# A change to a kernel

A Trainium2 kernel in Tile. Each change is traced through the code before it is run; then its result is given, and at the end why.

## The inputs

From the reference program:

~~~python
D_MODEL = 2048
BATCH = 1
SEQ = 256
DEPTH = 1
LRU_WIDTH = D_MODEL
LRU_HEADS = 16
LRU_HEAD_DIM = LRU_WIDTH // LRU_HEADS
CONV_W = 4
LRU_C = 8.0
HEAD_DIM = 128
N_Q_HEADS = 16
N_KV_HEADS = 4
GQA_GROUP = N_Q_HEADS // N_KV_HEADS
WINDOW = 128
ATTN_WIDTH = N_Q_HEADS * HEAD_DIM
KV_WIDTH = N_KV_HEADS * HEAD_DIM
N_BRANCHES = 2
C_IN = 2 * LRU_WIDTH + ATTN_WIDTH + 2 * KV_WIDTH + N_BRANCHES * D_MODEL
SPLITS = tuple(np.cumsum([LRU_WIDTH, LRU_WIDTH, ATTN_WIDTH, KV_WIDTH, KV_WIDTH]).tolist())
FFN_HIDDEN = int(math.ceil(8 * D_MODEL / 3 / 256) * 256)
N_MOD = 6
EPS = 1e-6
kernel_name = "hybrid_rglru_swa_sink_adaln_block"
_drawn_inputs = setup_inputs
def setup_inputs(seed: int = 0) -> dict:
    key = jax.random.key(seed)
    ks = jax.random.split(key, 24)
    f32 = jnp.float32
    def nrm(k, shape, scale):
        return jax.random.normal(k, shape, f32) * scale
    a0 = jax.random.uniform(ks[11], (DEPTH, LRU_WIDTH), f32, 0.9, 0.999)
    p0 = a0 ** (1.0 / LRU_C)
    lru_lambda = jnp.log(p0) - jnp.log1p(-p0)
    return {
        "x": nrm(ks[0], (BATCH, SEQ, D_MODEL), 1.0),
        "c": nrm(ks[1], (BATCH, D_MODEL), 1.0),
        "ada_w": nrm(ks[2], (DEPTH, D_MODEL, N_MOD * D_MODEL), D_MODEL ** -0.5),
        "ada_b": nrm(ks[3], (DEPTH, N_MOD * D_MODEL), 0.01),
        "norm1_g": 1.0 + nrm(ks[4], (DEPTH, D_MODEL), 0.02),
        "w_in": nrm(ks[5], (DEPTH, D_MODEL, C_IN), D_MODEL ** -0.5),
        "b_in": nrm(ks[6], (DEPTH, C_IN), 0.01),
        "conv_w": nrm(ks[7], (DEPTH, CONV_W, LRU_WIDTH), CONV_W ** -0.5),
        "conv_b": nrm(ks[8], (DEPTH, LRU_WIDTH), 0.01),
        "lru_wa": nrm(ks[9], (DEPTH, LRU_HEADS, LRU_HEAD_DIM, LRU_HEAD_DIM), LRU_HEAD_DIM ** -0.5),
        "lru_ba": nrm(ks[10], (DEPTH, LRU_WIDTH), 0.01),
        "lru_wx": nrm(ks[12], (DEPTH, LRU_HEADS, LRU_HEAD_DIM, LRU_HEAD_DIM), LRU_HEAD_DIM ** -0.5),
        "lru_bx": nrm(ks[13], (DEPTH, LRU_WIDTH), 0.01),
        "lru_lambda": lru_lambda,
        "sinks": nrm(ks[14], (DEPTH, N_Q_HEADS), 0.5),
        "w_lru_out": nrm(ks[15], (DEPTH, LRU_WIDTH, D_MODEL), LRU_WIDTH ** -0.5),
        "w_attn_out": nrm(ks[16], (DEPTH, ATTN_WIDTH, D_MODEL), ATTN_WIDTH ** -0.5),
        "w_o": nrm(ks[17], (DEPTH, D_MODEL, D_MODEL), D_MODEL ** -0.5),
        "norm2_g": 1.0 + nrm(ks[18], (DEPTH, D_MODEL), 0.02),
        "w_ffn_in": nrm(ks[19], (DEPTH, D_MODEL, 2 * FFN_HIDDEN), D_MODEL ** -0.5),
        "w_ffn_out": nrm(ks[20], (DEPTH, FFN_HIDDEN, D_MODEL), FFN_HIDDEN ** -0.5),
        "final_g": 1.0 + nrm(ks[21], (D_MODEL,), 0.02),
    }
def setup_inputs(seed=0):
    import zlib
    import numpy as np
    out = dict(_drawn_inputs(seed))
    spreads = {}
    factors = {'ada_b': 2.782,
     'norm1_g': 4.259,
     'b_in': 4.816,
     'conv_b': 5.821,
     'lru_ba': 40.35,
     'lru_bx': 27.97,
     'sinks': 7.97,
     'norm2_g': 4.583,
     'final_g': 7.701}
    for name, (base, spread) in spreads.items():
        noise = np.random.default_rng([zlib.crc32(name.encode()), seed]).standard_normal(out[name].shape)
        drawn = base * np.exp(spread * noise) if base else spread * noise
        out[name] = __import__('jax').numpy.asarray(drawn.astype(out[name].dtype))
    for name, factor in factors.items():
        out[name] = (out[name] * factor).astype(out[name].dtype)
    return out
~~~

## The kernel

This version passes the check below. Parts that the changes do not touch are left out, as marked.

~~~python
import math
from contextlib import ExitStack
import concourse.bass as bass
import concourse.tile as tile
from concourse import mybir
from concourse.masks import make_identity
from concourse._compat import with_exitstack
F32 = mybir.dt.float32
F32R = mybir.dt.float32r
AF = mybir.ActivationFunctionType
ALU = mybir.AluOpType
AX = mybir.AxisListType
PSUM = bass.MemoryType.PSUM
P = 128
D = 2048
S = 256
NK = D // P
HID = 5632
NH = HID // P
EPS = 1e-6
NEG = -1.0e30
QK = 128 ** -0.5
CH = 1024
V_C, V_N1, V_N2 = 0, 16, 32
V_BIN = 48
V_CW = V_BIN + 88
V_CB = V_CW + 64
V_BA, V_BX, V_LAM = V_CB + 16, V_CB + 32, V_CB + 48
V_ADA = V_CB + 64
V_SINK = V_ADA + 96
NV = V_SINK + 16
SL_U, SL_LG, SL_Q, SL_K, SL_V, SL_GL, SL_GA = 0, 4, 8, 12, 13, 14, 18
ADA_T = (0, 1, 2, 3, 4)
PIECES = ((0, 3), (3, 7), (7, 11), (11, 16))
AHEAD, N_HI, N_LO, N_ADA, N_B4 = 6, 4, 3, 2, 23
SLACK = 1.5
T_PE, T_DVE, T_ACT, T_DMA = 2.62 / 1024, 1.13 / 1024, 0.95 / 1024, 1.46 / 1024
@with_exitstack
def hybrid_layer(
    ctx: ExitStack, tc, vecs, x_t, c_row, ada_t, ada_g, w_in, bv_row, lru_w, w_lru, w_att, w_o,
    w_f1, w_f2a, w_f2b, w_f2c, fg_row, out,
):
    nc = tc.nc
    ctx.enter_context(tc.manual_schedule())
    const = ctx.enter_context(tc.tile_pool(name="const", bufs=1))
    wp = ctx.enter_context(tc.tile_pool(name="wp", bufs=1))
    hp = ctx.enter_context(tc.tile_pool(name="hp", bufs=2))
    bp = ctx.enter_context(tc.tile_pool(name="bp", bufs=N_B4))
    ap_ = ctx.enter_context(tc.tile_pool(name="ap", bufs=1))
    sp = ctx.enter_context(tc.tile_pool(name="sp", bufs=2))
    ps_w = ctx.enter_context(tc.tile_pool(name="ps_w", bufs=4, space=PSUM))
    ps_m = ctx.enter_context(tc.tile_pool(name="ps_m", bufs=4, space=PSUM))
    dp = ctx.enter_context(tc.tile_pool(name="dp", bufs=1, space=bass.MemoryType.DRAM))
    used = {"b4": 0, "m": 0}
    room = {"b4": N_B4 - 1, "m": 4}
    def free(b4=0, m=0):
        used["b4"] -= b4
        used["m"] -= m
    def b4(name, dt=F32, shape=(4, S)):
        used["b4"] += 1
        return bp.tile([P, *shape], dt, tag="b4", name=name)
    def wtile(name):
        return ps_w.tile([P, 2, S], F32, tag="w", name=name)
    def mtile(name):
        used["m"] += 1
        return ps_m.tile([P, 512], F32, tag="m", name=name)
    def f32(ap):
        return ap.bitcast(F32)
    def rows(t):
        return slice(t * P, (t + 1) * P)
    c_ = [b4(f"c{i}", F32, (CH,)) for i in range(2)]
    for i in range(2):
        nc.sync.dma_start(c_[i][0:1, :], c_row[:, i * CH:(i + 1) * CH])
    vec = const.tile([P, NV], F32, name="vec")
    nc.sync.dma_start(vec, vecs)
    def load_x(name):
        ts = []
        for q in range(4):
            t = b4(f"{name}{q}")
            nc.sync.dma_start(t, x_t[:, 4 * q:4 * q + 4, :])
            ts.append(t)
        return ts
    xT = load_x("xT")
    ones = const.tile([P, P], F32, name="ones")
    nc.vector.memset(ones, 1.0)
    cact = const.tile([P, NK], F32, name="cact")
    nc.scalar.activation(cact, vec[:, V_C:V_C + NK], AF.Silu)
    crow = ap_.tile([P, D], F32, tag="pal", name="crow")
    for i in range(4):
        ps = mtile(f"c_ps{i}")
        nc.tensor.matmul(
            ps, lhsT=ones[0:1, :], rhs=c_[i // 2][0:1, (i % 2) * 512:(i % 2 + 1) * 512], start=True, stop=True
        )
        nc.scalar.activation(crow[:, i * 512:(i + 1) * 512], ps, AF.Silu)
    free(b4=2, m=4)
    ident = const.tile([P, P], F32, name="ident")
    make_identity(nc, ident)
    mask = const.tile([P, 256], F32, name="mask")
    nc.vector.memset(mask, 0.0)
    nc.gpsimd.affine_select(
        out=mask[:, 0:P], in_=mask[:, 0:P], compare_op=ALU.is_gt, fill=NEG, base=0,
        pattern=[[1, P]], channel_multiplier=-1,
    )
    nc.gpsimd.affine_select(
# ... lines 105 to 107 left out
    eps_t = const.tile([P, 1], F32, name="eps_t")
    nc.vector.memset(eps_t, EPS)
    clock = {"pe": 0.0, "dve": 0.0, "act": 0.0, "dma": 0.0}
    def charge(dve=0.0, act=0.0):
        clock["dve"] = max(clock["dve"], clock["pe"]) + dve
        clock["act"] = max(clock["act"], clock["pe"]) + act
    def load_time(cols):
        clock["dma"] = max(clock["dma"], clock["pe"]) + cols * T_DMA
        return clock["dma"] + 2
    posts = []
    sides = []
    def run_posts():
        for g in list(posts):
            try:
                charge(*next(g))
            except StopIteration:
                posts.remove(g)
    class Side:
        def __init__(self, gen, most=1):
            self.gen, self.most = gen, most
            self.cost = next(gen)
        def fits(self):
            c = self.cost
            return all(n == 0 or used[k] + n <= room[k] for k, n in zip(("b4", "m"), c[2:4])) and (len(c) < 5 or c[4]())
        def advance(self, force=False):
            if self.cost is None or not (force or self.fits()):
                return False
            charge(*self.cost[:2])
            self.cost = next(self.gen, None)
            return True
        def finish(self):
            while self.cost is not None:
                if not self.advance():
                    clock["pe"] += 1
    def run_sides(end):
        for s in sides:
            for _ in range(s.most):
                if s.cost is None:
                    break
                if max(clock["dve"], clock["pe"]) + s.cost[0] > end + SLACK:
                    if s.fits():
                        return
                    break
                if max(clock["act"], clock["pe"]) + s.cost[1] > end + SLACK or not s.advance():
                    break
    items = []
    live = {}
    at = {"load": 0, "hi": 0, "lo": 0}
    def do_load(i):
        src, cols = items[i][0], items[i][1]
        raw = wp.tile([P, CH], F32, tag="raw", name=f"raw{i}", bufs=AHEAD - 1)
        nc.sync.dma_start(raw[:, :cols], src)
        live[i] = [raw, None, None, load_time(cols)]
    def do_hi(i):
        cols, keep = items[i][1], items[i][4]
        if keep:
            hi = b4(f"hi{i}", F32R, (CH,))
        else:
            hi = wp.tile([P, CH], F32R, tag="hi", name=f"hi{i}", bufs=N_HI)
        nc.scalar.copy(hi[:, :cols], live[i][0][:, :cols])
        clock["act"] = max(clock["act"], live[i][3])
        charge(0, cols * T_ACT)
        live[i][1], live[i][3] = hi, clock["act"]
    def do_lo(i):
        cols, keep = items[i][1], items[i][4]
        if keep:
            lo = b4(f"lo{i}", F32R, (CH,))
        else:
            lo = wp.tile([P, CH], F32R, tag="lo", name=f"lo{i}", bufs=N_LO)
        raw, hi = live[i][0], live[i][1]
        nc.vector.tensor_tensor(lo[:, :cols], raw[:, :cols], f32(hi[:, :cols]), op=ALU.subtract)
        clock["dve"] = max(clock["dve"], live[i][3])
        charge(cols * T_DVE, 0)
        live[i][2], live[i][3] = lo, clock["dve"]
        live[i][0] = None
    def upto(what, fn, n):
        while at[what] < min(n, len(items)):
            fn(at[what])
            at[what] += 1
    def step(i):
        _, cols, mm, post, _, weight = items[i]
        run_posts()
        upto("load", do_load, i + AHEAD)
        upto("hi", do_hi, i + N_HI)
        upto("lo", do_lo, i + N_LO)
        _, hi, lo, t = live.pop(i)
        clock["pe"] = max(clock["pe"], t)
        end = clock["pe"] + cols * T_PE * weight
        mm(hi, lo)
        run_sides(end)
        clock["pe"] = end
        if post is not None:
            posts.append(post())
    def mm3(ps, l, r, start, stop):
        (lh, ll), (rh, rl) = l, r
        nc.tensor.matmul(ps, lhsT=lh, rhs=rh, start=start, stop=False, skip_group_check=True)
        nc.tensor.matmul(ps, lhsT=lh, rhs=rl, start=False, stop=False, skip_group_check=True)
        nc.tensor.matmul(ps, lhsT=ll, rhs=rh, start=False, stop=stop, skip_group_check=True)
    def add_slab(slab, name, act, k0, k1, post, in_rows=False, before=None):
        banks = []
        def products(a, b):
            def go(hi, lo):
                if a == k0:
                    if before is not None:
                        before()
                    banks.extend(wtile(f"{name}_{k0}_{i}") for i in range(2))
                for kt in range(a, b):
                    first, last = kt == k0, kt == k1 - 1
                    ah, al = act(kt)
                    c0 = (kt - a) * 512
                    if in_rows:
                        w = (hi[:, c0:c0 + 512], lo[:, c0:c0 + 512])
                        for t in range(2):
                            mm3(
                                banks[t].rearrange("p j n -> p (j n)"), (ah[:, rows(t)], al[:, rows(t)]), w, first, last
                            )
                    else:
                        for f in range(4):
                            cs = slice(c0 + f * P, c0 + (f + 1) * P)
                            mm3(
                                banks[f // 2][:, f % 2, :], (hi[:, cs], lo[:, cs]), (ah, al), first and f % 2 == 0, last
                            )
            return go
        for a in range(k0, k1, 2):
            b = min(a + 2, k1)
            items.append((
                slab[:, a * 512:b * 512], (b - a) * 512, products(a, b), (lambda: post(banks)) if b == k1 else None,
                False, 1,
            ))
    modc = const.tile([P, 6, NK], F32, name="modc")
    def ada_cols(todo, first=()):
        got = {}
        def fetch(i):
            if i < len(first):
                raws = first[i]
            elif i < len(todo):
                raw = wp.tile([P, D], F32, tag="araw", name=f"aw{todo[i][0]}_{todo[i][1]}", bufs=N_ADA)
                nc.sync.dma_start(raw, ada_t[ADA_T.index(todo[i][0]), todo[i][1]])
                raws = [raw]
            else:
                return
            got[i] = raws, load_time(D)
        yield 0, 0
        for i in range(N_ADA - 1):
            fetch(i)
        for i, (m, kt) in enumerate(todo):
            yield D * T_DVE + 0.1, 0, 0, 0, lambda: got[i][1] < clock["pe"] + 1.5
            fetch(i + N_ADA - 1)
            raws = got.pop(i)[0]
            v = V_ADA + m * NK + kt
            start, dst = vec[:, v:v + 1], modc[:, m, kt:kt + 1]
            n = D // len(raws)
            for j, r in enumerate(raws):
                nc.vector.tensor_tensor_reduce(
                    out=r, in0=r, in1=crow[:, j * n:(j + 1) * n], op0=ALU.mult, op1=ALU.add, scale=1.0,
                    scalar=start, accum_out=dst,
                )
                start = dst
            if m in (1, 4):
                g = (V_N1 if m == 1 else V_N2) + kt
                nc.vector.scalar_tensor_tensor(dst, dst, 1.0, vec[:, g:g + 1], op0=ALU.add, op1=ALU.mult)
            if m == 0:
                yield from modulated(kt)
    h_hi = hp.tile([P, NK, S], F32R, tag="h", name="h_hi")
    h_lo = hp.tile([P, NK, S], F32R, tag="h", name="h_lo")
    def hact(kt):
        while kt not in h_done:
            if not ada.advance():
                clock["pe"] += 1
        return h_hi[:, kt, :], h_lo[:, kt, :]
    normed = {}
    def x_norm(q, rx):
        nc.vector.tensor_tensor(xT[q], xT[q], rx.unsqueeze(1).broadcast_to([P, 4, S]), op=ALU.mult)
        normed[q] = True
    h_done = set()
    def modulated(kt):
        q = kt // 4
        if q not in normed:
            yield 1.13, 0
            x_norm(q, rx)
        yield 0, 0.9
        tj = sp.tile([P, S], F32, tag="t2", name=f"hx{kt}")
        nc.scalar.activation(
            tj, xT[q][:, kt % 4, :], AF.Identity, bias=modc[:, 0, kt:kt + 1], scale=modc[:, 1, kt:kt + 1],
        )
        nc.scalar.copy(h_hi[:, kt, :], tj)
        yield 0.33, 0
        nc.vector.tensor_tensor(h_lo[:, kt, :], tj, f32(h_hi[:, kt, :]), op=ALU.subtract)
        h_done.add(kt)
        if len(h_done) == NK:
            free(b4=4)
    START = [s + g for g in range(4) for s in (SL_U, SL_LG)] + [SL_K, SL_V] + list(range(SL_Q, SL_Q + 4))
    ready = set()
    acc = {}
    def start_post(i, s):
        def post(banks):
            if i == 0:
                acc[s] = b4(f"acc{s}")
            a = acc[s]
            if i > 0:
                for b in range(2):
                    a2 = a[:, 2 * b:2 * b + 2, :]
                    nc.vector.tensor_tensor(a2, banks[b], a2, op=ALU.add)
                yield 1.2, 0
            elif s == SL_V:
                for b in range(2):
                    nc.vector.tensor_tensor(
                        a[:, 2 * b:2 * b + 2, :], banks[b], bvb.rearrange("p (j n) -> p j n", n=S), op=ALU.add
                    )
                yield 1.2, 0
            else:
                for f in range(4):
                    v = V_BIN + 4 * s + f
                    nc.scalar.activation(a[:, f, :], banks[f // 2][:, f % 2, :], AF.Identity, bias=vec[:, v:v + 1])
                yield 0, 1.6
            if i == 0 and s == SL_V:
                free(b4=1)
            if i == len(PIECES) - 1:
                ready.add(s)
        return post
    def piece_ready(i):
        k0, k1 = PIECES[i]
        def before():
            if i == len(PIECES) - 1:
                sides[:0] = mix
        return before
    for i, (k0, k1) in enumerate(PIECES):
        for s in START:
            add_slab(
                w_in[s], f"wi{s}", hact, k0, k1, start_post(i, s), s == SL_V,
                piece_ready(i) if s == START[0] else None,
            )
    items[1], items[2] = items[2], items[1]
    bcs = {}
    def ada_rows():
        got = []
        def fetch(c):
            if c < NK:
                raw = wp.tile([P, D], F32, tag="araw", name=f"ag{c}", bufs=N_ADA)
                nc.sync.dma_start(raw, ada_g[c])
                got.append((raw, load_time(D)))
        yield 0, 0
        fetch(0)
        pa = ap_.tile([P, D], F32, tag="pal", name="pa")
        for kt in range(NK):
            yield D * T_DVE, 0, 0, 0, lambda: got[kt][1] < clock["pe"] + 1.5
            fetch(kt + 1)
            raw = got[kt][0]
            if kt == 0:
                nc.vector.tensor_scalar(pa, raw, cact[:, 0:1], None, op0=ALU.mult)
            else:
                nc.vector.scalar_tensor_tensor(pa, raw, cact[:, kt:kt + 1], pa, op0=ALU.mult, op1=ALU.add)
        for c in range(4):
            yield 0.6, 0
            b = V_ADA + 5 * NK + 4 * c
            dg = sp.tile([P, 4, P], F32, tag="t2", name=f"dg{c}")
            nc.vector.tensor_tensor(
                dg, ident.unsqueeze(1).broadcast_to([P, 4, P]), vec[:, b:b + 4].unsqueeze(2).broadcast_to([P, 4, P]),
                op=ALU.mult,
            )
            yield 0, 0, 0, 1
            pb = mtile(f"pb{c}")
            cs = slice(c * 512, (c + 1) * 512)
            nc.tensor.matmul(pb, lhsT=ones, rhs=pa[:, cs], start=True, stop=False)
            nc.tensor.matmul(pb, lhsT=ones, rhs=dg.rearrange("p j n -> p (j n)"), start=False, stop=True)
            yield 0, 0.55
            nc.scalar.copy(pa[:, cs], pb)
            free(m=1)
        bcs[5] = pa
    nsp = const.tile([P, NK], F32, name="nsp")
    psp = const.tile([P, NK], F32, name="psp")
    def decay(_):
        lam = vec[:, V_LAM:V_LAM + NK]
        e_ = sp.tile([P, NK], F32, tag="sm", name="e_")
        z_ = sp.tile([P, NK], F32, tag="sm2", name="z_")
        w_ = sp.tile([P, NK], F32, tag="sm3", name="w_")
# ... lines 384 to 386 left out
        yield 0, 1.5
        nc.scalar.activation(z_, z_, AF.Exp, scale=-1.0)
        yield 1, 0
        nc.vector.tensor_scalar(w_, z_, 2.0, None, op0=ALU.add)
        nc.vector.reciprocal(w_, w_)
        nc.vector.tensor_tensor(z_, z_, w_, op=ALU.mult)
        nc.vector.tensor_tensor(w_, z_, z_, op=ALU.mult)
        nc.vector.memset(nsp, 1.0 / 19.0)
        for n in (17, 15, 13, 11, 9, 7, 5, 3, 1):
            if n in (15, 9, 3):
                yield 1, 0
            nc.vector.tensor_tensor(nsp, nsp, w_, op=ALU.mult)
            nc.vector.tensor_scalar(nsp, nsp, 1.0 / n, None, op0=ALU.add)
        yield 1, 0
        nc.vector.tensor_tensor(nsp, nsp, z_, op=ALU.mult)
        nc.vector.tensor_scalar(e_, e_, 0.0, None, op0=ALU.max)
        nc.vector.scalar_tensor_tensor(psp, nsp, 2.0, e_, op0=ALU.mult, op1=ALU.add)
        nc.vector.tensor_scalar(nsp, psp, -8.0, None, op0=ALU.mult)
        nc.vector.tensor_scalar(psp, psp, 8.0, None, op0=ALU.mult)
        ready.add("decay")
    y_hi, y_lo = {}, {}
    def lru(g):
        yield 0, 0, 4, 0, lambda: {SL_U + g, SL_LG + g, "decay"} <= ready
        u, gate = acc[SL_U + g], acc[SL_LG + g]
        lw = b4(f"lw{g}", F32, (2, 4, P))
        uc, r, ig = b4(f"uc{g}"), b4(f"r{g}"), b4(f"ig{g}")
        nc.sync.dma_start(lw, lru_w[g])
        for j in range(4):
            if j % 2 == 0:
                yield 2.4, 0
            h = 4 * g + j
            cw = lambda k: vec[:, V_CW + 16 * k + h:V_CW + 16 * k + h + 1]
            nc.vector.tensor_scalar(
                uc[:, j, :], u[:, j, :], cw(3), vec[:, V_CB + h:V_CB + h + 1], op0=ALU.mult, op1=ALU.add
            )
            for k in range(3):
# ... lines 423 to 426 left out
        waiting = []
        def sigmoids():
            for ps, dst, i, vb in waiting:
                for j in range(2):
                    h = 4 * g + 2 * i + j
                    nc.scalar.activation(dst[:, 2 * i + j, :], ps[:, j, :], AF.Sigmoid, bias=vec[:, vb + h:vb + h + 1])
            waiting.clear()
            free(m=2)
        for i in range(2):
# ... lines 436 to 438 left out
            for w, dst, vb in ((0, r, V_BA), (1, ig, V_BX)):
                ps = mtile(f"lr{g}{w}{i}").rearrange("p (j n) -> p j n", n=S)
                for j in range(2):
# ... lines 442 to 444 left out
                    )
                waiting.append((ps, dst, i, vb))
        free(b4=1)
        yield 0, 1.4
# ... lines 449 to 470 left out
        free(b4=5)
# ... lines 472 to 476 left out
        free(b4=1)
        y_hi[g], y_lo[g] = yh, yl
    at_hi, at_lo = {}, {}
    def attention(g):
# ... lines 481 to 485 left out
        for blk in range(2):
# ... lines 487 to 509 left out
            mx = sp.tile([P, 4], F32, tag="mx", name=f"mx{g}{blk}")
            nm = sp.tile([P, 4], F32, tag="nm", name=f"nm{g}{blk}")
            den = sp.tile([P, 4], F32, tag="den", name=f"den{g}{blk}")
            es = sp.tile([P, 4], F32, tag="es", name=f"es{g}{blk}")
# ... lines 514 to 535 left out
            for kb in range(blk + 1):
                pT = sp.tile([P, 512], F32, tag="t2", name=f"pT{g}{blk}{kb}")
# ... lines 538 to 551 left out
        free(b4=2)
        at_hi[g], at_lo[g] = oh, ol
    def mixers(todo):
        for f, g in todo:
            yield from f(g)
    gl, ga, m_hi, m_lo = {}, {}, {}, {}
    def gate_post(s, i, to):
        def post(banks):
            dst = b4(f"gate{s}")
            for f in range(4):
                b = V_BIN + 4 * s + f
                nc.scalar.activation(dst[:, f, :], banks[f // 2][:, f % 2, :], AF.Sigmoid, bias=vec[:, b:b + 1])
            to[i] = dst
            yield 0, 1.8
        return post
    def lru_post(s):
        def post(banks):
            if s == 3:
                free(b4=8)
            for i in range(2):
                a2 = gl[s][:, 2 * i:2 * i + 2, :]
                nc.vector.tensor_tensor(a2, banks[i], a2, op=ALU.mult)
            yield 1.2, 0
        return post
# ... lines 576 to 592 left out
    def force(g):
        return any([m.advance() for m in mix])
    def of(his, los, until=None):
        def act(kt):
            g = kt // 4
            while until is not None and g not in los:
                assert until(g), (used, [x.cost for x in mix])
            while until is None and g not in los:
                run_posts()
            return his[kt // 4][:, kt % 4, :], los[kt // 4][:, kt % 4, :]
        return act
# ... lines 604 to 613 left out
    x1d = dp.tile([S, D], F32, name="x1d")
# ... lines 615 to 638 left out
    def x_first():
        ada.finish()
    for s in range(4):
        add_slab(w_o[s], f"wo{s}", mact, 0, NK, o_post(s), before=x_first if s == 3 else None)
    def rows_of(s, t):
        pt = mtile(f"ptx{s}{t}")
        for j in range(4):
            nc.tensor.transpose(pt[:, j * P:(j + 1) * P], x1T[s][:, j, rows(t)], ident)
        return pt
    def rows_out(s, t, pt):
        xr = b4(f"xr{s}{t}", F32, (512,))
        nc.scalar.copy(xr, pt)
        nc.sync.dma_start(x1d[rows(t), s * 512:(s + 1) * 512], xr)
        free(b4=1, m=1)
    h2 = {}
    def second_norm():
# ... lines 655 to 659 left out
        hh = h2["hi"] = hp.tile([P, NK, S], F32R, tag="h", name="h2_hi")
        hl = h2["lo"] = hp.tile([P, NK, S], F32R, tag="h", name="h2_lo")
        ps = mtile("r2_ps")[:, 0:S]
# ... lines 663 to 665 left out
        sq = b4("sq3")
# ... lines 667 to 675 left out
        nc.scalar.activation(r2, ps, AF.Sqrt, bias=eps_t, scale=1.0 / D)
        nc.vector.reciprocal(r2, r2)
        free(m=1)
# ... lines 679 to 682 left out
        def scaled(p):
            for kt in (2 * p, 2 * p + 1):
                xk = x1T[kt // 4][:, kt % 4, :]
                nc.vector.scalar_tensor_tensor(xk, xk, modc[:, 4, kt:kt + 1], r2, op0=ALU.mult, op1=ALU.mult)
        def high(p):
            for kt in (2 * p, 2 * p + 1):
                nc.scalar.activation(
                    hh[:, kt, :], x1T[kt // 4][:, kt % 4, :], AF.Identity, bias=modc[:, 3, kt:kt + 1]
                )
        def low(p):
            for kt in (2 * p, 2 * p + 1):
                nc.vector.scalar_tensor_tensor(
                    hl[:, kt, :], x1T[kt // 4][:, kt % 4, :], modc[:, 3, kt:kt + 1], f32(hh[:, kt, :]),
                    op0=ALU.add, op1=ALU.subtract,
                )
        def rest():
            pts = []
            for p in range(NK // 2):
                if p < 4:
                    rows_out(2 + p // 2, p % 2, rows_of(2 + p // 2, p % 2))
                for stage, ahead in ((low, 1), (scaled, 3), (high, 2)):
                    if p + ahead < NK // 2:
                        stage(p + ahead)
                yield 1.33, 1.4
# ... lines 707 to 716 left out
    def gate_f_post(s):
        def post(banks):
            sg = silu[s] = b4(f"sg{s}")
            for i in range(2):
                nc.scalar.activation(sg[:, 2 * i:2 * i + 2, :], banks[i], AF.Silu)
            yield 0, 1.1
        return post
# ... lines 724 to 743 left out
    def last_first():
        ada_ffn.finish()
        x2 = fin["x2"] = hp.tile([P, 2, D], F32, tag="h", name="x2")
        fin["fg"] = hp.tile([P, D], F32, tag="h", name="fgb")
        fin["ss"] = const.tile([P, 2, 4], F32, name="ss3")
        for n in range(3):
            for t in range(2):
                pool, tag = ((ps_w, "w"), (ps_m, "m"))[n // 2]
                fin[t, n] = pool.tile([P, 512], F32, tag=tag, name=f"pf{t}{n}")
    def fetch_last():
        yield 0, 0
        nc.sync.dma_start(fin["fg"], fg_row.partition_broadcast(P))
        for t in range(2):
            yield 0, 0
            nc.sync.dma_start(fin["x2"][:, t, :], x1d[rows(t), :])
    def out_products(jobs, t2=(0, 1), hold=None, after=None):
        def go(hi, lo):
            if hold is not None:
                hold.extend((hi, lo, j) for j in jobs)
# ... lines 763 to 765 left out
            for t in t2:
                for kt in sorted({j[0] for j in jobs}):
                    ah, al = fact(kt)
                    mine = [j for j in jobs if j[0] == kt]
                    for k, (l, w) in enumerate(((ah, hi), (ah, lo), (al, hi))):
                        for _, n, c0 in mine:
                            if (t, n) not in fin:
                                fin[t, n] = mtile(f"pl{t}")
                            nc.tensor.matmul(
                                fin[t, n], lhsT=l[:, rows(t)], rhs=w[:, c0:c0 + 512],
                                start=kt == 0 and k == 0, stop=kt == NH - 1 and k == 2,
                            )
            if after is not None:
                after()
        return go
    def residual(t, n):
        x2, ds_ = fin["x2"][:, t, n * 512:(n + 1) * 512], slice(n * 512, (n + 1) * 512)
        y = sp.tile([P, 512], F32, tag="t2", name=f"y{t}{n}")
        nc.vector.tensor_tensor(y, fin[t, n], bcs[5][:, ds_], op=ALU.mult)
        nc.vector.tensor_tensor(x2, y, x2, op=ALU.add)
        yield
        nc.scalar.activation(y, x2, AF.Square, accum_out=fin["ss"][:, t, n:n + 1])
    def first_blocks():
        for n in range(3):
            for t in range(2):
                g = residual(t, n)
                next(g)
                yield 1.2, 0
                next(g, None)
                yield 0, 0.7
        for t in range(2):
            x2 = fin["x2"][:, t, :3 * 512]
            nc.vector.tensor_tensor(x2, x2, fin["fg"][:, :3 * 512], op=ALU.mult)
            yield 1.7, 0
    for kt in range(0, NH, 2):
        for i in range(2):
            items.append((w_f2a[kt + i], CH, out_products([(kt + i, 0, 0), (kt + i, 1, 512)]), None, False, 1))
        items.append((
            w_f2b[kt // 2], CH, out_products([(kt, 2, 0), (kt + 1, 2, 512)]),
            first_blocks if kt == NH - 2 else None, False, 1,
        ))
    N_HOLD = 4
    held = []
    def finish(t):
        for _ in residual(t, 3):
            pass
        st = sp.tile([P, 1], F32, tag="st", name=f"st3{t}")
        nc.vector.tensor_reduce(st, fin["ss"][:, t, :], axis=AX.X, op=ALU.add)
        r = sp.tile([P, 1], F32, tag="r3", name=f"r3{t}")
        nc.scalar.activation(r, st, AF.Sqrt, bias=eps_t, scale=1.0 / D)
        nc.vector.reciprocal(r, r)
        x2, fg, o = fin["x2"][:, t, :], fin["fg"], out[rows(t), :]
        nc.scalar.activation(x2[:, :1024], x2[:, :1024], AF.Copy, scale=r)
        nc.sync.dma_start(o[:, :1024], x2[:, :1024])
        nc.vector.scalar_tensor_tensor(x2[:, 1536:], x2[:, 1536:], r, fg[:, 1536:], op0=ALU.mult, op1=ALU.mult)
        nc.vector.tensor_scalar(x2[:, 1024:1536], x2[:, 1024:1536], r, None, op0=ALU.mult)
        nc.sync.dma_start(o[:, 1024:], x2[:, 1024:])
    def last_rows():
        for hi, lo, j in held:
            out_products([j], (1,))(hi, lo)
    for kt in range(0, NH, 2):
        late = kt >= NH - 2 * N_HOLD
        items.append((
            w_f2c[kt // 2], CH,
            out_products(
                [(kt, 3, 0), (kt + 1, 3, 512)], (0,) if late else (0, 1), held if late else None,
                last_rows if kt == NH - 2 else None,
            ),
            None, late, 0.5 if late else 1,
        ))
    todo = iter([(decay, 0)] + [(f, g) for f in (lru, attention) for g in range(4)])
    mix = [Side(mixers(todo)) for _ in range(2)]
    ada_ffn = Side(ada_rows())
    cols = [(m, kt) for kt in range(NK) for m in (1, 0)] + [(m, kt) for m in (2, 4, 3) for kt in range(NK)]
    first = []
    for i in range(4):
        parts = []
        for j in range(2):
            n = 2 * i + j
            r = wp.tile([P, CH], F32, tag="raw", name=f"af{n}", bufs=AHEAD - 1) if n < 5 else b4(f"af{n}", F32, (CH,))
            nc.sync.dma_start(r, ada_t[ADA_T.index(cols[i][0]), cols[i][1], :, j * CH:(j + 1) * CH])
            parts.append(r)
        first.append(parts)
    upto("load", do_load, AHEAD - 1)
    ada = Side(ada_cols(cols, first), 2)
    sides.append(ada)
    sqx = []
    for q in range(4):
        sq = b4(f"sqx{q}")
        nc.scalar.activation(sq, xT[q], AF.Square)
        sqx.append(sq)
    rx_ps = mtile("rx_ps")[:, 0:S]
    for kt in range(NK):
        nc.tensor.matmul(rx_ps, lhsT=ones, rhs=sqx[kt // 4][:, kt % 4, :], start=kt == 0, stop=kt == NK - 1)
    rx = const.tile([P, S], F32, name="rx")
    nc.scalar.activation(rx, rx_ps, AF.Sqrt, bias=eps_t, scale=1.0 / D)
    free(b4=7, m=1)
    ada.advance(True)
    ada.advance(True)
    nc.vector.reciprocal(rx, rx)
    x_norm(0, rx)
    while 0 not in h_done:
        ada.advance(True)
    upto("hi", do_hi, N_HI - 1)
    while 1 not in h_done:
        ada.advance(True)
    bvb = b4("bvb", F32, (512,))
    nc.sync.dma_start(bvb, bv_row.partition_broadcast(P))
    clock.update(pe=0.0, dve=0.0, act=0.0, dma=0.0)
    for i in range(len(items)):
        step(i)
    finish(0)
    finish(1)
def _layout(i):
    import numpy as np
    f = lambda n: np.asarray(i[n])
    col = lambda v: v.reshape(-1, P).T
    def slabs(w):
        n = w.shape[1] // 512
        return w.reshape(NK, P, n, 512).transpose(2, 1, 0, 3).reshape(n, P, NK * 512)
    def pairs(w):
        return w.reshape(NH // 2, 2, P, 512).transpose(0, 2, 1, 3).reshape(NH // 2, P, CH)
    ada_w, ada_b = f("ada_w")[0], f("ada_b")[0]
    vecs = np.concatenate(
        [col(f("c")[0]), col(f("norm1_g")[0]), col(f("norm2_g")[0]), col(f("b_in")[0])]
        + [col(f("conv_w")[0, k]) for k in range(4)]
        + [col(f("conv_b")[0]), col(f("lru_ba")[0]), col(f("lru_bx")[0]), col(f("lru_lambda")[0]), col(ada_b)]
        + [np.broadcast_to(f("sinks")[0], (P, 16))],
        axis=1,
    )
    a_t = np.stack([ada_w[:, m * D:(m + 1) * D].T.reshape(NK, P, D) for m in ADA_T])
    lru = np.stack([f("lru_wa")[0], f("lru_wx")[0]]).reshape(2, 4, 4, P, P).transpose(1, 3, 0, 2, 4)
    w2 = f("w_ffn_out")[0]
    made = {
        "vecs": vecs, "x_t": f("x")[0].T.reshape(NK, P, S).transpose(1, 0, 2), "c_row": f("c"), "ada_t": a_t, "ada_g": ada_w[:, 5 * D:].reshape(NK, P, D),
        "w_in": slabs(f("w_in")[0]), "bv_row": f("b_in")[0, 6656:7168], "lru_w": lru,
        "w_lru": slabs(f("w_lru_out")[0]), "w_att": slabs(f("w_attn_out")[0]), "w_o": slabs(f("w_o")[0]),
        "w_f1": slabs(f("w_ffn_in")[0]), "w_f2a": w2[:, :CH].reshape(NH, P, CH),
        "w_f2b": pairs(w2[:, CH:CH + 512]), "w_f2c": pairs(w2[:, CH + 512:]),
        "fg_row": f("final_g"),
    }
    return {k: np.ascontiguousarray(v) for k, v in made.items()}
def kernel(**inputs):
    import concourse.bacc as _bacc
    from concourse.bass_utils import run_bass_kernel_spmd as _run
    nc = _bacc.Bacc("TRN2", target_bir_lowering=False, num_devices=1)
    arrays, args = {}, []
    for name, a in _layout(inputs).items():
        arrays[f"in_{name}_dram"] = a
        args.append(
            nc.dram_tensor(f"in_{name}_dram", a.shape, mybir.dt.from_np(a.dtype), kind="ExternalInput").ap()
        )
    args.append(nc.dram_tensor("out_dram", (S, D), F32, kind="ExternalOutput").ap())
    with tile.TileContext(nc) as tc:
        hybrid_layer(tc, *args)
    r = _run(nc, [arrays], core_ids=[0])
    return r.results[0]["out_dram"].reshape(1, S, D)
~~~

## The check

Each version is built for the chip and then run in the instruction-level simulator with its race detector on. The run must end, and the outputs must be finite and agree with the reference within bounds. A version can fail by a data race, a semaphore race, a deadlock, NaN or inf, wrong values, a read of memory that it has not written, or a refusal by the build. The simulator fills memory that was never written with NaN and refuses most reads of bytes that still belong to an earlier tile. Tile gives a tile its slot at its first write; tiles of one tag take their slots in the order in which the code first writes them, while other ready work may be reordered; a deadlock over slots is found when the kernel is built.

## Change 1, to the kernel above

~~~diff
--- before.py
+++ after.py
@@ -32,12 +32,14 @@
 SL_U, SL_LG, SL_Q, SL_K, SL_V, SL_GL, SL_GA = 0, 4, 8, 12, 13, 14, 18
 ADA_T = (0, 1, 2, 3, 4)
 PIECES = ((0, 3), (3, 7), (7, 11), (11, 16))
-AHEAD, N_HI, N_LO, N_ADA, N_B4 = 6, 4, 3, 2, 23
-SLACK = 1.5
+AHEAD, N_HI, N_LO, N_ADA, N_B4 = 6, 4, 3, 4, 23
+SLACK, LATE, T_START = 2.0, 1.5, (32.0, 38.0)
+N_SPARE, N_WARM = 3, 6
+N_K = 1
 T_PE, T_DVE, T_ACT, T_DMA = 2.62 / 1024, 1.13 / 1024, 0.95 / 1024, 1.46 / 1024
 @with_exitstack
 def hybrid_layer(
-    ctx: ExitStack, tc, vecs, x_t, c_row, ada_t, ada_g, w_in, bv_row, lru_w, w_lru, w_att, w_o,
+    ctx: ExitStack, tc, vecs, x_t, c_row, ada_k, ada_t, ada_g, w_in, bv_row, lru_w, w_lru, w_att, w_o,
     w_f1, w_f2a, w_f2b, w_f2c, fg_row, out,
 ):
     nc = tc.nc
@@ -83,15 +85,31 @@
     xT = load_x("xT")
     ones = const.tile([P, P], F32, name="ones")
     nc.vector.memset(ones, 1.0)
+    def warm(n):
+        ps = mtile("warm")
+        for _ in range(n):
+            nc.tensor.matmul(ps[:, 0:P], lhsT=ones, rhs=ones, start=True, stop=True)
+        free(m=1)
+    warm(N_WARM)
     cact = const.tile([P, NK], F32, name="cact")
     nc.scalar.activation(cact, vec[:, V_C:V_C + NK], AF.Silu)
     crow = ap_.tile([P, D], F32, tag="pal", name="crow")
+    sqx = []
+    def square(q):
+        sqx.append(b4(f"sqx{q}"))
+        nc.scalar.activation(sqx[q], xT[q], AF.Square)
+        if q > 0:
+            nc.vector.tensor_tensor(sqx[0], sqx[0], sqx[q], op=ALU.add)
     for i in range(4):
         ps = mtile(f"c_ps{i}")
         nc.tensor.matmul(
             ps, lhsT=ones[0:1, :], rhs=c_[i // 2][0:1, (i % 2) * 512:(i % 2 + 1) * 512], start=True, stop=True
         )
         nc.scalar.activation(crow[:, i * 512:(i + 1) * 512], ps, AF.Silu)
+        for q in ((0, 1), (2,), (3,), ())[i]:
+            square(q)
+    for n in (2, 1):
+        nc.vector.tensor_tensor(sqx[0][:, 0:n, :], sqx[0][:, 0:n, :], sqx[0][:, n:2 * n, :], op=ALU.add)
     free(b4=2, m=4)
     ident = const.tile([P, P], F32, name="ident")
     make_identity(nc, ident)
@@ -135,6 +153,9 @@
             charge(*self.cost[:2])
             self.cost = next(self.gen, None)
             return True
+        def finish_to(self, there):
+            while not there():
+                assert self.advance(True)
         def finish(self):
             while self.cost is not None:
                 if not self.advance():
@@ -235,67 +256,82 @@
                 False, 1,
             ))
     modc = const.tile([P, 6, NK], F32, name="modc")
-    def ada_cols(todo, first=()):
-        got = {}
-        def fetch(i):
-            if i < len(first):
-                raws = first[i]
-            elif i < len(todo):
-                raw = wp.tile([P, D], F32, tag="araw", name=f"aw{todo[i][0]}_{todo[i][1]}", bufs=N_ADA)
-                nc.sync.dma_start(raw, ada_t[ADA_T.index(todo[i][0]), todo[i][1]])
-                raws = [raw]
+    class Halves:
+        def __init__(self, srcs):
+            self.srcs, self.got, self.n, self.own = srcs, [], 0, 0
+            self.spare = lambda: False
+        def fetch(self):
+            while self.n < len(self.srcs):
+                if self.own < N_ADA:
+                    t = wp.tile([P, CH], F32, tag="araw", name=f"aw{self.n}", bufs=N_ADA)
+                    self.own += 1
+                    kind = "own"
+                elif self.spare():
+                    t = b4(f"aw{self.n}", F32, (CH,))
+                    kind = "b4"
+                else:
+                    return
+                nc.sync.dma_start(t, self.srcs[self.n])
+                self.n += 1
+                self.got.append((t, kind, load_time(CH)))
+        def here(self):
+            return bool(self.got) and self.got[0][2] < clock["pe"] + LATE
+        def take(self):
+            t, kind, _ = self.got.pop(0)
+            if kind == "own":
+                self.own -= 1
             else:
-                return
-            got[i] = raws, load_time(D)
+                free(b4=1)
+            return t
+    cols_done = set()
+    def ada_cols(todo, halves):
         yield 0, 0
-        for i in range(N_ADA - 1):
-            fetch(i)
-        for i, (m, kt) in enumerate(todo):
-            yield D * T_DVE + 0.1, 0, 0, 0, lambda: got[i][1] < clock["pe"] + 1.5
-            fetch(i + N_ADA - 1)
-            raws = got.pop(i)[0]
+        for m, kt in todo:
             v = V_ADA + m * NK + kt
             start, dst = vec[:, v:v + 1], modc[:, m, kt:kt + 1]
-            n = D // len(raws)
-            for j, r in enumerate(raws):
+            for j in range(2):
+                if not halves.got:
+                    halves.fetch()
+                yield CH * T_DVE + 0.1, 0, 0, 0, halves.here
+                r = halves.take()
                 nc.vector.tensor_tensor_reduce(
-                    out=r, in0=r, in1=crow[:, j * n:(j + 1) * n], op0=ALU.mult, op1=ALU.add, scale=1.0,
+                    out=r, in0=r, in1=crow[:, j * CH:(j + 1) * CH], op0=ALU.mult, op1=ALU.add, scale=1.0,
                     scalar=start, accum_out=dst,
                 )
                 start = dst
+                halves.fetch()
             if m in (1, 4):
                 g = (V_N1 if m == 1 else V_N2) + kt
                 nc.vector.scalar_tensor_tensor(dst, dst, 1.0, vec[:, g:g + 1], op0=ALU.add, op1=ALU.mult)
-            if m == 0:
-                yield from modulated(kt)
+            cols_done.add((m, kt))
     h_hi = hp.tile([P, NK, S], F32R, tag="h", name="h_hi")
     h_lo = hp.tile([P, NK, S], F32R, tag="h", name="h_lo")
     def hact(kt):
         while kt not in h_done:
-            if not ada.advance():
+            if not hmod.advance() and not ada.advance():
                 clock["pe"] += 1
         return h_hi[:, kt, :], h_lo[:, kt, :]
-    normed = {}
-    def x_norm(q, rx):
+    normed = set()
+    h_done = set()
+    def x_norm(q):
         nc.vector.tensor_tensor(xT[q], xT[q], rx.unsqueeze(1).broadcast_to([P, 4, S]), op=ALU.mult)
-        normed[q] = True
-    h_done = set()
-    def modulated(kt):
-        q = kt // 4
-        if q not in normed:
-            yield 1.13, 0
-            x_norm(q, rx)
-        yield 0, 0.9
-        tj = sp.tile([P, S], F32, tag="t2", name=f"hx{kt}")
-        nc.scalar.activation(
-            tj, xT[q][:, kt % 4, :], AF.Identity, bias=modc[:, 0, kt:kt + 1], scale=modc[:, 1, kt:kt + 1],
-        )
-        nc.scalar.copy(h_hi[:, kt, :], tj)
-        yield 0.33, 0
-        nc.vector.tensor_tensor(h_lo[:, kt, :], tj, f32(h_hi[:, kt, :]), op=ALU.subtract)
-        h_done.add(kt)
-        if len(h_done) == NK:
-            free(b4=4)
+        normed.add(q)
+    def modulated():
+        for kt in range(NK):
+            q = kt // 4
+            if q not in normed:
+                yield 1.13, 0
+                x_norm(q)
+            yield 0, 0.9, 0, 0, lambda: {(0, kt), (1, kt)} <= cols_done
+            tj = sp.tile([P, S], F32, tag="t2", name=f"hx{kt}")
+            nc.scalar.activation(
+                tj, xT[q][:, kt % 4, :], AF.Identity, bias=modc[:, 0, kt:kt + 1], scale=modc[:, 1, kt:kt + 1],
+            )
+            nc.scalar.copy(h_hi[:, kt, :], tj)
+            yield 0.33, 0
+            nc.vector.tensor_tensor(h_lo[:, kt, :], tj, f32(h_hi[:, kt, :]), op=ALU.subtract)
+            h_done.add(kt)
+        free(b4=4)
     START = [s + g for g in range(4) for s in (SL_U, SL_LG)] + [SL_K, SL_V] + list(range(SL_Q, SL_Q + 4))
     ready = set()
     acc = {}
@@ -330,6 +366,7 @@
         def before():
             if i == len(PIECES) - 1:
                 sides[:0] = mix
+                halves.spare = lambda: False
         return before
     for i, (k0, k1) in enumerate(PIECES):
         for s in START:
@@ -340,23 +377,19 @@
     items[1], items[2] = items[2], items[1]
     bcs = {}
     def ada_rows():
-        got = []
-        def fetch(c):
-            if c < NK:
-                raw = wp.tile([P, D], F32, tag="araw", name=f"ag{c}", bufs=N_ADA)
-                nc.sync.dma_start(raw, ada_g[c])
-                got.append((raw, load_time(D)))
+        got = Halves([ada_g[kt, :, j * CH:(j + 1) * CH] for kt in range(NK) for j in range(2)])
         yield 0, 0
-        fetch(0)
+        got.fetch()
         pa = ap_.tile([P, D], F32, tag="pal", name="pa")
         for kt in range(NK):
-            yield D * T_DVE, 0, 0, 0, lambda: got[kt][1] < clock["pe"] + 1.5
-            fetch(kt + 1)
-            raw = got[kt][0]
-            if kt == 0:
-                nc.vector.tensor_scalar(pa, raw, cact[:, 0:1], None, op0=ALU.mult)
-            else:
-                nc.vector.scalar_tensor_tensor(pa, raw, cact[:, kt:kt + 1], pa, op0=ALU.mult, op1=ALU.add)
+            for j in range(2):
+                yield CH * T_DVE, 0, 0, 0, got.here
+                raw, p = got.take(), pa[:, j * CH:(j + 1) * CH]
+                if kt == 0:
+                    nc.vector.tensor_scalar(p, raw, cact[:, 0:1], None, op0=ALU.mult)
+                else:
+                    nc.vector.scalar_tensor_tensor(p, raw, cact[:, kt:kt + 1], p, op0=ALU.mult, op1=ALU.add)
+                got.fetch()
         for c in range(4):
             yield 0.6, 0
             b = V_ADA + 5 * NK + 4 * c
@@ -836,42 +869,74 @@
     todo = iter([(decay, 0)] + [(f, g) for f in (lru, attention) for g in range(4)])
     mix = [Side(mixers(todo)) for _ in range(2)]
     ada_ffn = Side(ada_rows())
-    cols = [(m, kt) for kt in range(NK) for m in (1, 0)] + [(m, kt) for m in (2, 4, 3) for kt in range(NK)]
+    cols = [(m, kt) for kt in range(NK) for m in (1, 0) if m == 0 or kt >= N_K] + [(m, kt) for m in (2, 4, 3) for kt in range(NK)]
+    halves = Halves([
+        ada_t[ADA_T.index(m), kt, :, j * CH:(j + 1) * CH] for m, kt in cols for j in range(2)
+    ])
+    ada = Side(ada_cols(cols, halves), 3)
+    hmod = Side(modulated(), 2)
+    sides.extend((hmod, ada))
     first = []
-    for i in range(4):
+    for kt in range(N_K):
         parts = []
         for j in range(2):
-            n = 2 * i + j
-            r = wp.tile([P, CH], F32, tag="raw", name=f"af{n}", bufs=AHEAD - 1) if n < 5 else b4(f"af{n}", F32, (CH,))
-            nc.sync.dma_start(r, ada_t[ADA_T.index(cols[i][0]), cols[i][1], :, j * CH:(j + 1) * CH])
+            r = b4(f"ak{kt}{j}", F32, (CH,))
+            nc.sync.dma_start(r, ada_k[kt, :, j * CH:(j + 1) * CH])
             parts.append(r)
         first.append(parts)
-    upto("load", do_load, AHEAD - 1)
-    ada = Side(ada_cols(cols, first), 2)
-    sides.append(ada)
-    sqx = []
-    for q in range(4):
-        sq = b4(f"sqx{q}")
-        nc.scalar.activation(sq, xT[q], AF.Square)
-        sqx.append(sq)
+    for n, w in ((2, 1), (6, 2), (10, AHEAD - 1)):
+        halves.spare = lambda: halves.n < n
+        halves.fetch()
+        upto("load", do_load, w)
     rx_ps = mtile("rx_ps")[:, 0:S]
-    for kt in range(NK):
-        nc.tensor.matmul(rx_ps, lhsT=ones, rhs=sqx[kt // 4][:, kt % 4, :], start=kt == 0, stop=kt == NK - 1)
+    nc.tensor.matmul(rx_ps, lhsT=ones, rhs=sqx[0][:, 0, :], start=True, stop=True)
     rx = const.tile([P, S], F32, name="rx")
     nc.scalar.activation(rx, rx_ps, AF.Sqrt, bias=eps_t, scale=1.0 / D)
-    free(b4=7, m=1)
+    free(b4=4, m=1)
+    scales = []
+    for kt, halves_k in enumerate(first):
+        ps = mtile(f"sc{kt}")
+        for k in range(NK):
+            h, c0 = halves_k[k // 8], (k % 8) * P
+            nc.tensor.matmul(
+                ps[:, 0:1], lhsT=h[:, c0:c0 + P], rhs=cact[:, k:k + 1], start=k == 0, stop=k == NK - 1
+            )
+        scales.append(ps)
+    def scale_col(kt):
+        v = V_ADA + NK + kt
+        dst = modc[:, 1, kt:kt + 1]
+        nc.vector.tensor_tensor(dst, scales[kt][:, 0:1], vec[:, v:v + 1], op=ALU.add)
+        nc.vector.scalar_tensor_tensor(dst, dst, 1.0, vec[:, V_N1 + kt:V_N1 + kt + 1], op0=ALU.add, op1=ALU.mult)
+        cols_done.add((1, kt))
+        free(b4=2, m=1)
+    halves.spare = lambda: len(halves.got) - halves.own < N_SPARE
+    def until(cols):
+        while not cols <= cols_done:
+            ada.advance(True)
     ada.advance(True)
+    until({(0, 0)})
+    nc.vector.reciprocal(rx, rx)
+    hmod.advance()
+    scale_col(0)
+    hmod.advance(True)
+    upto("hi", do_hi, 1)
     ada.advance(True)
-    nc.vector.reciprocal(rx, rx)
-    x_norm(0, rx)
-    while 0 not in h_done:
-        ada.advance(True)
-    upto("hi", do_hi, N_HI - 1)
-    while 1 not in h_done:
-        ada.advance(True)
+    hmod.advance(True)
+    upto("lo", do_lo, 1)
+    until({(1, 1), (0, 1)})
+    hmod.advance(True)
+    upto("hi", do_hi, 2)
+    ada.advance(True)
+    hmod.advance(True)
+    upto("lo", do_lo, 2)
+    until({(1, 2), (0, 2)})
+    hmod.advance(True)
+    upto("hi", do_hi, 4)
+    hmod.advance(True)
+    upto("lo", do_lo, 4)
     bvb = b4("bvb", F32, (512,))
     nc.sync.dma_start(bvb, bv_row.partition_broadcast(P))
-    clock.update(pe=0.0, dve=0.0, act=0.0, dma=0.0)
+    clock.update(pe=T_START[0], dve=T_START[1], act=T_START[1])
     for i in range(len(items)):
         step(i)
     finish(0)
@@ -896,8 +961,10 @@
     a_t = np.stack([ada_w[:, m * D:(m + 1) * D].T.reshape(NK, P, D) for m in ADA_T])
     lru = np.stack([f("lru_wa")[0], f("lru_wx")[0]]).reshape(2, 4, 4, P, P).transpose(1, 3, 0, 2, 4)
     w2 = f("w_ffn_out")[0]
+    a_k = ada_w[:, D:D + N_K * P].reshape(NK, P, N_K, P).transpose(2, 1, 0, 3).reshape(N_K, P, D)
     made = {
-        "vecs": vecs, "x_t": f("x")[0].T.reshape(NK, P, S).transpose(1, 0, 2), "c_row": f("c"), "ada_t": a_t, "ada_g": ada_w[:, 5 * D:].reshape(NK, P, D),
+        "vecs": vecs, "x_t": f("x")[0].T.reshape(NK, P, S).transpose(1, 0, 2), "c_row": f("c"), "ada_k": a_k,
+        "ada_t": a_t, "ada_g": ada_w[:, 5 * D:].reshape(NK, P, D),
         "w_in": slabs(f("w_in")[0]), "bv_row": f("b_in")[0, 6656:7168], "lru_w": lru,
         "w_lru": slabs(f("w_lru_out")[0]), "w_att": slabs(f("w_attn_out")[0]), "w_o": slabs(f("w_o")[0]),
         "w_f1": slabs(f("w_ffn_in")[0]), "w_f2a": w2[:, :CH].reshape(NH, P, CH),
~~~

### Trace

1. Hunks in order.
   - Constants: `N_ADA` 2→4, and new `LATE`, `T_START`, `N_SPARE`, `N_WARM`, `N_K`. There is a new DRAM argument `ada_k`.
   - `warm(6)` takes one "m" PSUM tile. The squares move up, and `sqx[0]` becomes an accumulator.
   - `Side.finish_to` is added, with no printed caller.
   - `Halves` gives [P,1024] tiles in tag "araw" (4 slots), or b4 tiles when spare. `ada_cols` works in halves.
   - `modulated` becomes its own side, `hmod`. `before()` turns sparing off at the last piece. `ada_rows` works in halves.
   - The prologue has new loads, one rx matmul, the matmuls of `scales`, and an interleaved start. `_layout` adds `a_k`.

2. Arguments. `made` gives c_row, `ada_k`, `ada_t`, and the signature has the same order. "araw" was 2×8192 bytes and is now 4×4096 bytes, so space does not grow.

3. Warm and "m". `ones` is memset before `warm`. The tiles warm, c_ps0, c_ps1 and c_ps2 fill four banks, and c_ps3 takes warm's after its matmuls, which stand earlier on PE. rx_ps and sc0 follow c_ps tiles that `crow`'s Silu has read. `free` balances each. Nobody reads warm's bank under that name.

4. Sum of squares. At i=0 `square(0)` and `square(1)` run, then 2, then 3. Each q>0 is added to `sqx[0]` on VectorE, with Tile placing the waits. n=2 adds planes 2:4 to 0:2, and n=1 adds plane 1 to plane 0. Plane 0 holds all 16 terms, and `lhsT=ones` sums the partitions. This equals the old 16-matmul result up to rounding. `eps_t` is written before the Sqrt reads it.

5. The scale column. `a_k` is reshaped to (k,p,n,col), then transposed to (n,p,k,col). Half k//8, offset (k%8)*128, holds row 128k+p and column D+col. The matmul contracts p with `cact[:, k]`, which is silu(c[128k+p]). Sixteen accumulate with start only at k=0, alone in sc0's bank. Output [128,1] fp32 fits a bank, and both operands are fp32 in SBUF. `scale_col` adds ada_b at V_ADA+16+0, which is m=1, kt=0, then applies (1+s)·g as before. VectorE has one PSUM tensor input. `cols` omits exactly (1,0).

6. b4 at the start. c 2, xT 4, sqx 4, ak 2. The fetch loop with n=2 takes four "araw" tiles (halves.n=4). n=6 takes two b4 and n=10 takes four. That is 18 tiles in all against 23 slots. The lambda reads `n` at call time within its own trip, and it is replaced afterwards. Five raw tiles fill five slots.

7. Prologue generator by hand.
   - The first `ada.advance(True)` stops before half 0. `until({(0,0)})` takes aw0 and aw1, and each take is followed by the reduce and only then `fetch()`. So aw10's DMA comes after the last reader of aw0.
   - `hmod.advance()` runs `x_norm(0)` after the reciprocal, then `scale_col(0)`, then the activation of kt 0 with both modc columns written.
   - One half of (1,1) is taken, then h_lo 0. `until` takes three more and kt 1 follows. One plus three more finish kt 2, making ten takes.
   - `h_done` is {0,1,2}. Every modc column is written before its activation.

8. Is `upto("lo", do_lo, 4)` a deadlock? Tag "lo" has `N_LO` = 3, so lo3 needs lo0's slot, and lo0's readers are item 0's matmuls, emitted later in `step(0)`. VectorE then stalls at lo3. Item 0 needs hi0, lo0, h_hi and h_lo of kt 0 and 1, and fresh "w" banks, all emitted ahead of lo3 on VectorE and ScalarE. The PE queue ahead of it holds only rx_ps and sc0 work.

9. Step 8 continued: nothing on sync blocks item 0 either, since raw0 is already loaded. raw5 waits for hi0 and lo0 only. So item 0 runs, lo0 is released, and lo3 proceeds: a stall, not a cycle. Acquiring before the release is emitted is within the builder's reach: the earlier version loads raw0 into a slot whose af0 reader `ada.advance(True)` emits later. hi0..hi3 fit four slots. In `step(0)` the `lo` target of 3 is already met; in `step(1)` 4 is met; `step(2)` creates lo4 after item 1's matmuls.

10. Middle trips, b4. After take 10 the spare rule holds at most 3 b4 halves. xT 4 + acc 14 + 3 = 21, and `bvb` is freed when SL_V posts, before all 14 acc exist. That stays within 23. At the last piece `halves.spare = lambda: False` stops growth, and the lru side asks `fits()` with 4 against 22. The up to three remaining b4 halves drain as `ada` moves. Lines of lru, attention and the gate items are left out, so their full peak cannot be formed.

11. Can `ada` starve? If `got` is empty, `fetch()` runs before the yield and own=0 admits a tile, so `here` becomes true once `clock["pe"]` grows. In `hact` either side advances or pe rises. The `hmod` condition needs (0,kt) and (1,kt), and `ada` supplies those in order. `free(b4=4)` runs in the same `next` that adds kt 15. There are 79 columns, 158 halves and 158 takes.

12. `ada_rows`. 32 halves, 32 takes. kt=0 writes both halves of `pa` before they are accumulated. The scalar `cact[:, kt]` matches. It shares "araw" with `ada`, and pa shares "pal" with crow. Where `ada_ffn` is appended is left out, and that hazard predates the change. modc 3 and 4 are settled by `ada.finish()` in `x_first`. The read of modc row 2 in o_post is left out.

13. Second half of a column: the j=1 reduce has scalar=dst and accum_out=dst, as the earlier two-part columns had. Tile orders it after j=0.

14. Weighing. Nothing followed ends in a fault. The riskiest new access is lo3's slot, closed by item 0's matmuls in `mm(hi, lo)`, which depend only on instructions ahead of lo3. What remains is b4 pressure in unprinted parts. The forecast is a pass.

Verdict before the run: it passes the check (chance of passing: 82 in 100).

### Result

The version passed the check.

## Why change 1 passed

A near version deadlocked:

~~~text
DeadlockException: Deadlock detected!
Tile acc4_388 (needed by I-389, InstActivation from kernel.py::338) is waiting for a slot of tag 'b4' of pool 'bp' (bufs=23); all of that tag's slots are held by acc0_365, aw13_202, aw14_204, aw15_206, aw16_208, aw17_210, aw18_212, aw19_214, aw20_216, aw21_218, aw22_220, aw26_246, aw27_249, aw28_253, aw29_256, aw30_340, aw31_344, aw32_347, bvb_262, xT0_89, xT1_91, xT2_93, xT3_95.
Tile aw33_444 (needed by I-445, InstDMACopy from kernel.py::255) is waiting for a slot of tag 'araw' of pool 'wp' (bufs=4); all of that tag's slots are held by aw12_200, aw23_223, aw24_227, aw25_232.
[cut]
~~~

From that version to this one (the hunks that bear on the fault; 5 others are left out):

~~~diff
--- before.py
+++ after.py
@@ -34,11 +34,11 @@
 PIECES = ((0, 3), (3, 7), (7, 11), (11, 16))
 AHEAD, N_HI, N_LO, N_ADA, N_B4 = 6, 4, 3, 4, 23
-SLACK, LATE = 2.0, 1.5
-SPARE = (22, 22)
-N_FIRST = 4
+SLACK, LATE, T_START = 2.0, 1.5, (32.0, 38.0)
+N_SPARE, N_WARM = 3, 6
+N_K = 1
 T_PE, T_DVE, T_ACT, T_DMA = 2.62 / 1024, 1.13 / 1024, 0.95 / 1024, 1.46 / 1024
 @with_exitstack
 def hybrid_layer(
-    ctx: ExitStack, tc, vecs, x_t, c_row, ada_t, ada_g, w_in, bv_row, lru_w, w_lru, w_att, w_o,
+    ctx: ExitStack, tc, vecs, x_t, c_row, ada_k, ada_t, ada_g, w_in, bv_row, lru_w, w_lru, w_att, w_o,
     w_f1, w_f2a, w_f2b, w_f2c, fg_row, out,
 ):
@@ -858,36 +877,65 @@
     hmod = Side(modulated(), 2)
     sides.extend((hmod, ada))
-    for n, w in ((4, 1), (8, 2), (12, AHEAD - 1)):
+    first = []
+    for kt in range(N_K):
+        parts = []
+        for j in range(2):
+            r = b4(f"ak{kt}{j}", F32, (CH,))
+            nc.sync.dma_start(r, ada_k[kt, :, j * CH:(j + 1) * CH])
+            parts.append(r)
+        first.append(parts)
+    for n, w in ((2, 1), (6, 2), (10, AHEAD - 1)):
         halves.spare = lambda: halves.n < n
         halves.fetch()
         upto("load", do_load, w)
-    sqx = []
-    for q in range(4):
-        sq = b4(f"sqx{q}")
-        nc.scalar.activation(sq, xT[q], AF.Square)
-        sqx.append(sq)
     rx_ps = mtile("rx_ps")[:, 0:S]
-    for kt in range(NK):
-        nc.tensor.matmul(rx_ps, lhsT=ones, rhs=sqx[kt // 4][:, kt % 4, :], start=kt == 0, stop=kt == NK - 1)
+    nc.tensor.matmul(rx_ps, lhsT=ones, rhs=sqx[0][:, 0, :], start=True, stop=True)
     rx = const.tile([P, S], F32, name="rx")
     nc.scalar.activation(rx, rx_ps, AF.Sqrt, bias=eps_t, scale=1.0 / D)
     free(b4=4, m=1)
-    halves.spare = lambda: used["b4"] < SPARE[len(acc) > 0]
-    for _ in range(N_FIRST):
-        ada.advance(True)
+    scales = []
+    for kt, halves_k in enumerate(first):
+        ps = mtile(f"sc{kt}")
+        for k in range(NK):
+            h, c0 = halves_k[k // 8], (k % 8) * P
+            nc.tensor.matmul(
+                ps[:, 0:1], lhsT=h[:, c0:c0 + P], rhs=cact[:, k:k + 1], start=k == 0, stop=k == NK - 1
+            )
+        scales.append(ps)
+    def scale_col(kt):
+        v = V_ADA + NK + kt
+        dst = modc[:, 1, kt:kt + 1]
+        nc.vector.tensor_tensor(dst, scales[kt][:, 0:1], vec[:, v:v + 1], op=ALU.add)
+        nc.vector.scalar_tensor_tensor(dst, dst, 1.0, vec[:, V_N1 + kt:V_N1 + kt + 1], op0=ALU.add, op1=ALU.mult)
+        cols_done.add((1, kt))
+        free(b4=2, m=1)
+    halves.spare = lambda: len(halves.got) - halves.own < N_SPARE
+    def until(cols):
+        while not cols <= cols_done:
+            ada.advance(True)
+    ada.advance(True)
+    until({(0, 0)})
     nc.vector.reciprocal(rx, rx)
-    x_norm(0)
-    while (0, 0) not in cols_done:
-        ada.advance(True)
-    while 0 not in h_done:
-        hmod.advance(True)
-    upto("hi", do_hi, N_HI - 1)
-    while (0, 1) not in cols_done:
-        ada.advance(True)
-    while 1 not in h_done:
-        hmod.advance(True)
+    hmod.advance()
+    scale_col(0)
+    hmod.advance(True)
+    upto("hi", do_hi, 1)
+    ada.advance(True)
+    hmod.advance(True)
+    upto("lo", do_lo, 1)
+    until({(1, 1), (0, 1)})
+    hmod.advance(True)
+    upto("hi", do_hi, 2)
+    ada.advance(True)
+    hmod.advance(True)
+    upto("lo", do_lo, 2)
+    until({(1, 2), (0, 2)})
+    hmod.advance(True)
+    upto("hi", do_hi, 4)
+    hmod.advance(True)
+    upto("lo", do_lo, 4)
     bvb = b4("bvb", F32, (512,))
     nc.sync.dma_start(bvb, bv_row.partition_broadcast(P))
-    clock.update(pe=0.0, dve=0.0, act=0.0, dma=0.0)
+    clock.update(pe=T_START[0], dve=T_START[1], act=T_START[1])
     for i in range(len(items)):
         step(i)
~~~

The place most likely to break is the `b4` pool. `acc[s] = b4(f"acc{s}")` in `start_post` takes a slot with no `fits()` test, so look-ahead loads must leave room for the accumulators.

The passing line is `halves.spare = lambda: len(halves.got) - halves.own < N_SPARE`, with `N_SPARE` 3. The prologue's six `b4` halves (aw4 to aw9) fall to three by the tenth take. Four xT, fourteen acc and three halves make 21. When `bvb` is still held, just before SL_V is posted, at most ten acc exist, giving 4 + 10 + 3 + 1 = 18. Both lie below 23.

The near version had `used["b4"] < SPARE[len(acc) > 0]`, with 22 in both cases. Loads could therefore fill nearly the whole pool. Its message lists the holders: acc0, bvb, four xT and 17 aw halves, exactly 23, while acc4 waits. The readers of the held halves likely stand behind work on VectorE that needs what ScalarE produces after acc4's activation; the message is cut, so this link is likely.

The rule: a slot is held until its tile's reads and writes are done, and, as the task says, first writes within a tag keep code order. `sides[:0] = mix` is followed by `halves.spare = lambda: False`, which stops new spare loads before the mixers ask for four.

On a chip. No chip run of this version is shown, and a pass in the simulator leaves that open.

The trace in hindsight. Step 10 decided it: the cap of 3 and the sum 4 + 14 + 3 = 21 are right, and the near version's 17 aw holders show what that cap prevents. Step 14 ranked lo3 above it; the run shows lo3's stall resolves, as steps 8 and 9 argued, so that doubt is settled too.
Step 8 is false in "The PE queue ahead of it holds only rx_ps and sc0 work": six `warm` matmuls and four for c_ps also stand there, beside one for rx_ps and sixteen for sc0. All depend only on earlier instructions, so the conclusion stands.
The peak with lru, attention and gate tiles, and the place of `ada_ffn`, rested on left-out lines; the pass settles them for the build and simulator only.

To carry over. When look-ahead loads borrow slots from a pool whose other users allocate without a check, count the borrowed tiles by their own cap and add every unchecked user at its peak. A threshold on total use just below the pool size leaves those users almost no room.
